# Start-up of the two-layer trunk: conditioning row in PSUM, its ScalarE copy, and the first-layer modulation scales on VectorE

A Trainium2 kernel in raw Bass, reviewed for correctness before it was run.

## The reference

~~~python
import jax, jax.numpy as jnp
from jax import lax
import numpy as np
D_MODEL = 1024
BATCH = 1
SEQ = 512
DEPTH = 2
MIX_WIDTH = D_MODEL
CONV_WIDTH = MIX_WIDTH // 2
CONV_GROUPS = 8
CONV_K = 3
RET_HEADS = 4
RET_WIDTH = MIX_WIDTH - CONV_WIDTH
RET_HEAD_DIM = RET_WIDTH // RET_HEADS
CHUNK = 128
D_FF = 4 * D_MODEL
ROPE_BASE = 10000.0
EPS = 1e-6
N_MOD = 6
IN_SIZES = (CONV_WIDTH, CONV_WIDTH, CONV_WIDTH, RET_WIDTH, RET_WIDTH, RET_WIDTH, RET_WIDTH)
IN_COLS = sum(IN_SIZES)
IN_SPLITS = [int(s) for s in np.cumsum(IN_SIZES)[:-1]]
kernel_name = "hybrid_shortconv_retention_adaln_trunk"
def rms_norm(x, g):
    xf = x.astype(jnp.float32)
    y = xf * lax.rsqrt(jnp.mean(xf * xf, axis=-1, keepdims=True) + EPS)
    return (y * g.astype(jnp.float32)).astype(x.dtype)
def rope_tables(t, d):
    inv_freq = ROPE_BASE ** (-jnp.arange(0, d, 2, dtype=jnp.float32) / d)
    ang = jnp.arange(t, dtype=jnp.float32)[:, None] * inv_freq[None, :]
    return jnp.cos(ang), jnp.sin(ang)
def apply_rope(u, cos, sin):
    half = u.shape[-1] // 2
    u1, u2 = u[..., :half], u[..., half:]
    cs, sn = cos[None, :, None, :], sin[None, :, None, :]
    return jnp.concatenate([u1 * cs - u2 * sn, u1 * sn + u2 * cs], axis=-1)
def short_conv(u, w):
    return lax.conv_general_dilated(
        u, w[:, None, :].astype(u.dtype), window_strides=(1,),
        padding=[(CONV_K - 1, 0)], dimension_numbers=('NWC', 'WIO', 'NWC'),
        feature_group_count=u.shape[-1])
def retention_chunkwise(q, k, v):
    b, t, h, d = q.shape
    n = t // CHUNK
    log_g = jnp.log1p(-jnp.exp2(-5.0 - jnp.arange(h, dtype=jnp.float32)))
    idx = jnp.arange(CHUNK, dtype=jnp.float32)
    diff = idx[:, None] - idx[None, :]
    causal = diff >= 0
    inner_decay = jnp.where(causal[None],
                            jnp.exp(log_g[:, None, None] * jnp.where(causal, diff, 0.0)[None]),
                            0.0)
    xi = jnp.exp(log_g[:, None] * (idx + 1.0)[None])
    zeta = jnp.exp(log_g[:, None] * (CHUNK - 1.0 - idx)[None])
    chunk_decay = jnp.exp(log_g * CHUNK)
    qc = q.reshape(b, n, CHUNK, h, d)
    kc = k.reshape(b, n, CHUNK, h, d)
    vc = v.reshape(b, n, CHUNK, h, d)
    scores = jnp.einsum('bnihd,bnjhd->bnhij', qc, kc) * inner_decay[None, None]
    inner = jnp.einsum('bnhij,bnjhe->bnihe', scores, vc)
    kv = jnp.einsum('bnjhd,bnjhe,hj->nbhde', kc, vc, zeta)
    def step(state, kv_n):
        return state * chunk_decay[None, :, None, None] + kv_n, state
    _, states = lax.scan(step, jnp.zeros((b, h, d, d), jnp.float32), kv)
    cross = jnp.einsum('bnihd,nbhde,hi->bnihe', qc, states, xi)
    return (inner + cross).reshape(b, t, h, d)
def setup_inputs(seed: int = 0) -> dict:
    key = jax.random.key(seed)
    ks = jax.random.split(key, 14)
    f32 = jnp.float32
    x = jax.random.normal(ks[0], (BATCH, SEQ, D_MODEL), f32)
    c = jax.random.normal(ks[1], (BATCH, D_MODEL), f32)
    norm1_g = 1.0 + 0.05 * jax.random.normal(ks[2], (DEPTH, D_MODEL), f32)
    w_in = jax.random.normal(ks[3], (DEPTH, D_MODEL, IN_COLS), f32) * D_MODEL ** -0.5
    conv_w = jax.random.normal(ks[4], (DEPTH, CONV_K, CONV_WIDTH), f32) * CONV_K ** -0.5
    ret_norm_g = 1.0 + 0.05 * jax.random.normal(ks[5], (DEPTH, RET_WIDTH), f32)
    w_out = jax.random.normal(ks[6], (DEPTH, MIX_WIDTH, D_MODEL), f32) * MIX_WIDTH ** -0.5
    norm2_g = 1.0 + 0.05 * jax.random.normal(ks[7], (DEPTH, D_MODEL), f32)
    w_up = jax.random.normal(ks[8], (DEPTH, D_MODEL, D_FF), f32) * D_MODEL ** -0.5
    w_down = jax.random.normal(ks[9], (DEPTH, D_FF, D_MODEL), f32) * D_FF ** -0.5
    w_ada = jax.random.normal(ks[10], (DEPTH, D_MODEL, N_MOD * D_MODEL), f32) * (0.5 * D_MODEL ** -0.5)
    b_ada = 0.02 * jax.random.normal(ks[11], (DEPTH, N_MOD * D_MODEL), f32)
    final_g = 1.0 + 0.05 * jax.random.normal(ks[12], (D_MODEL,), f32)
    return {"x": x, "c": c, "norm1_g": norm1_g, "w_in": w_in, "conv_w": conv_w,
            "ret_norm_g": ret_norm_g, "w_out": w_out, "norm2_g": norm2_g,
            "w_up": w_up, "w_down": w_down, "w_ada": w_ada, "b_ada": b_ada,
            "final_g": final_g}
def reference(x, c, norm1_g, w_in, conv_w, ret_norm_g, w_out, norm2_g,
              w_up, w_down, w_ada, b_ada, final_g):
    b, t, _ = x.shape
    cos, sin = rope_tables(t, RET_HEAD_DIM)
    c_act = jax.nn.silu(c)
    for l in range(DEPTH):
        mod = (c_act @ w_ada[l] + b_ada[l])[:, None, :]
        sh1, sc1, g1, sh2, sc2, g2 = jnp.split(mod, N_MOD, axis=-1)
        h = rms_norm(x, norm1_g[l]) * (1.0 + sc1) + sh1
        proj = h @ w_in[l]
        cb, cc, cu, q, k, v, gr = jnp.split(proj, IN_SPLITS, axis=-1)
        y_conv = cb * short_conv(cc * cu, conv_w[l])
        qh = apply_rope(q.astype(jnp.float32).reshape(b, t, RET_HEADS, RET_HEAD_DIM), cos, sin)
        kh = apply_rope(k.astype(jnp.float32).reshape(b, t, RET_HEADS, RET_HEAD_DIM), cos, sin)
        kh = kh * (RET_HEAD_DIM ** -0.5)
        vh = v.astype(jnp.float32).reshape(b, t, RET_HEADS, RET_HEAD_DIM)
        o = retention_chunkwise(qh, kh, vh)
        mu = jnp.mean(o, axis=-1, keepdims=True)
        var = jnp.mean(jnp.square(o - mu), axis=-1, keepdims=True)
        o = ((o - mu) * lax.rsqrt(var + EPS)).reshape(b, t, RET_WIDTH)
        o = (o * ret_norm_g[l].astype(jnp.float32)).astype(x.dtype)
        y_ret = jax.nn.silu(gr) * o
        mix = jnp.concatenate([y_conv, y_ret], axis=-1) @ w_out[l]
        x = x + g1 * mix
        h2 = rms_norm(x, norm2_g[l]) * (1.0 + sc2) + sh2
        x = x + g2 * (jnp.square(jax.nn.relu(h2 @ w_up[l])) @ w_down[l])
    return rms_norm(x, final_g)
_drawn_inputs = setup_inputs
def setup_inputs(seed=0):
    import zlib
    import numpy as np
    out = dict(_drawn_inputs(seed))
    spreads = {}
    factors = {'ret_norm_g': 5.365}
    for name, (base, spread) in spreads.items():
        noise = np.random.default_rng([zlib.crc32(name.encode()), seed]).standard_normal(out[name].shape)
        drawn = base * np.exp(spread * noise) if base else spread * noise
        out[name] = __import__('jax').numpy.asarray(drawn.astype(out[name].dtype))
    for name, factor in factors.items():
        out[name] = (out[name] * factor).astype(out[name].dtype)
    return out
~~~

## The kernel before

This version failed with a data race:

~~~text
PsumBankConflict: PSUM bank conflict (core 0): DVE READ(ps) and the earlier Activation READ(ps) both use PSUM bank 6, partitions 0-31, and nothing orders them: the earlier instruction is Activation instruction #12 and engine DVE is only synchronized with Activation instructions through #11. Two engines may not access one 2048-byte PSUM bank within the same 32-partition quadrant at the same time, reads included and whether or not their bytes overlap (here partitions 0-127 on Activation and 0-127 on DVE): the bank is one single-ported RAM per partition and the hardware does not arbitrate. On trn2 the NEFF runs to completion and NRT reports TRAINIUM_NC_ERROR_TYPE_PSUM_COLLISION (NRT_EXEC_COMPLETED_WITH_ERR, code 1004), a colliding read can return corrupted data and a colliding Activation or DVE write is mostly dropped; measured for every pairing of a PE write, an Activation read or write and a DVE read or write in one block, clean across quadrants and across banks. Order the two with a semaphore wait, or put them on different banks. (neuron-cc's scheduler fences such pairs, in a pass concourse does not run; Tile serializes the accesses to each PSUM bank.)
Prior Instruction I-3001 : ACT TensorCopy wait:S[c_ps]>=1 out=[dt.float32@c_act_set:[[1024, 128], [1, 512]]] in=[dt.float32@ps_set+3072:[[4096, 128], [1, 512]]]  update:S[c_ready]++1
[cut]
~~~

Parts that the change does not touch are left out, as marked.

~~~python
from contextlib import ExitStack
import concourse.bass as bass
from concourse import mybir
P = 128
D = 1024
T = 512
DEPTH = 2
KT = D // P
HEADS = 4
EPS = 1e-6
SLOTS = 4
UNITS = 100
STEPS = UNITS // SLOTS
MODS = 6 * KT
TOKEN_TILES = T // P
HALVES = (slice(0, T // 2), slice(T // 2, T))
WHOLE = slice(0, T)
HALVES_D = (slice(0, D // 2), slice(D // 2, D))
SQ_MIX, SQ_MLP = 4 + 2 * 4, 6 + 2 * 2
SQ = SQ_MIX + SQ_MLP
FIRST_MODS = 2 * KT
HALF_TILES = 16
SCALES_FIRST = 2
U_V, U_QK, U_HEAD, U_OUT = 0, 4, 12, 28
U_UP = (36, 68)
U_DOWN = (52, 84)
EA_QK, EA_HEAD, EA_UP = 0, 8, (16, 32)
EA = 48
ED_HEAD, ED_OUT, ED_DOWN = 0, 8, (20, 28)
ED = 38
XS_H, XS_Y, XS_H2, XS_U = 0, 16, 24, (40, 56)
XS = 72
C_G1, C_G2, C_CONV, C_RET = 0, 8, 16, 28
PARAMS = 32
# ... lines 35 to 37 left out
ALU = mybir.AluOpType
ACT = mybir.ActivationFunctionType
AX_X = mybir.AxisListType.X
def trunk(nc, xT, c_cols, weights, ada, params, bias, final_g, identity, tables, outT):
    with ExitStack() as ctx:
        def sb(name, shape, dt=F32):
            return ctx.enter_context(nc.sbuf_tensor(name, shape, dt))
        def sem(name):
            return ctx.enter_context(nc.semaphore(name))
# ... lines 47 to 114 left out
        ps = ctx.enter_context(nc.psum_tensor("ps", [P, 8, T], F32))
        S_BANK = (4, 5, 6, 6)
        S_COL = (0, 0, 0, 256)
        S_AT = (0, 512, 896, 1152)
        STAT, RMS, O = 4, 5, 7
        OUT_BANK = ((6, 7, 0, 1), (2, 3, 6, 7))
        QK_BANK = (6, 7, 2, 3)
        DOWN_BANK = ((2, 3), (6, 7))
# ... lines 123 to 132 left out
        consts = sem("consts")
        c_exp, c_step, c_ps, c_ready = sem("c_exp"), sem("c_step"), sem("c_ps"), sem("c_ready")
        w_hi_done = sem("w_hi_done")
        w_lo_done = sem("w_lo_done")
# ... lines 137 to 246 left out
        def _(pe):
# ... lines 248 to 349 left out
            for i in range(2):
                pe.wait_ge(c_step, 4 + i)
                nc.tensor.matmul(ps[:, 6 + i, :], ones[:], ada_raw[:, 0, i * T:(i + 1) * T], start=True, stop=True
                                 ).then_inc(c_ps, 1)
            pe.wait_ge(x_added, KT - 1)
            mean_squares(0, 0, 0, TOKEN_TILES)
            spread(0, 1, WHOLE)
            pe.wait_ge(c_ready, 2)
            pe.wait_ge(mean_ready, 1)
            pe.wait_ge(w_lo_done, 2 * SLOTS)
# ... lines 360 to 467 left out
        def _(act):
# ... lines 469 to 524 left out
            for i in range(2):
                act.wait_ge(c_ps, i + 1)
                nc.scalar.copy(c_act[:, HALVES_D[i]], ps[:, 6 + i, :]).then_inc(c_ready, 1)
            def first_split(j):
                act.wait_ge(w_in[j], 16)
# ... lines 530 to 607 left out
                            nc.scalar.copy(u_hi[:, bass.ds(i * 4 + j, 1), :].rearrange("p a t -> p (a t)"),
                                           buf_b[:, j % 2, :]).then_inc(xs_hi, 1)
                    if half == 0:
                        with act.Fori(0, 4) as i:
                            for j in range(SLOTS):
                                split_hi(l, i + 13, j)
                added = l * SQ + SQ_MIX
                with act.Fori(0, 3) as i:
                    for m in range(2):
                        split_hi(l, i + 21, 2 * m)
                        act.wait_ge(evac_dve, l * ED + i * 2 + (2 + ED_DOWN[1] + m + 1))
                        act.wait_ge(ssum_added, added + i * 2 + m + 1)
                        nc.scalar.activation(buf_a[:, m, :], x[:, bass.ds(i * 2 + m, 1), :].rearrange("p a t -> p (a t)"),
                                             ACT.Square).then_inc(sq_ready, 1)
                        split_hi(l, i + 21, 2 * m + 1)
                def down_square(half, m):
                    act.wait_ge(evac_dve, l * ED + (2 + ED_DOWN[1] + 6 + half * 2 + m + 1))
                    square(added, 6 + half * 2 + m, x[:, 6 + m, HALVES[half]], HALVES[half])
                for m in range(2):
                    down_square(0, m)
                with act.If(l < DEPTH - 1):
                    between(l, 24, l * 2 + 2, 0, lambda j: down_square(1, j // 2) if j % 2 else None)
                with act.If(l > DEPTH - 2):
                    norm_root(l * 2 + 2, 0)
                    down_square(1, 0)
                    down_square(1, 1)
                    norm_root(l * 2 + 2, 1)
        @block.vector
        def _(dve):
            def split_lo(l, step, j):
                dve.wait_ge(w_hi_done, l * UNITS + step * SLOTS + (SLOTS + j + 1))
                nc.vector.tensor_tensor(w_lo[:, j, :], w_raw[:, j, :], w_hi[:, j, :].bitcast(F32), ALU.subtract
                                        ).then_inc(w_lo_done, 1)
            def pe_has(l, u):
                dve.wait_ge(pe_unit, l * UNITS + u + (SLOTS + 1))
            def reduce_ada(use, slot, j, pair):
                dve.wait_ge(ada_in[slot], use * 16 + 16)
                if j == 0:
                    dve.wait_ge(mod_added, pair + KT)
                nc.vector.tensor_tensor_reduce(out=ada_raw[:, slot, :], in0=ada_raw[:, slot, :], in1=c_act[:],
                                               scale=1.0, scalar=0.0, op0=ALU.mult, op1=ALU.add,
                                               accum_out=ada_sum[:, j:j + 1]).then_inc(ada_done, 1)
            def add_bias(pair, col):
                dve.wait_ge(ada_done, pair * 2 + (SLOTS + 2))
                nc.vector.tensor_tensor(mod[:, bass.ds(col, 2)], ada_sum[:],
                                        bia[:, bass.ds(below(pair * 2 + FIRST_MODS, DEPTH * MODS, 2), 2)],
                                        ALU.add).then_inc(mod_added, 1)
            def early_ada(l, b):
                pair = l * (MODS // 2) + b // 2
                reduce_ada(l * (4 if b % SLOTS >= 2 else 20) + b // SLOTS, b % SLOTS, b % 2, pair)
                if b % 2:
                    add_bias(pair, FIRST_MODS + b - 1)
            def ada_pair(l, p, col, j, later=False):
                if isinstance(p, int) and p == 11:
                    reduce_ada(l * 4 + 3, 2 + j, j, l * (MODS // 2) + p)
                else:
                    reduce_ada(l * 20 + p - (4 if later else 3), j, j, l * (MODS // 2) + p)
                if j:
                    add_bias(l * (MODS // 2) + p, col)
            def xs_low(l, i, out, full, hi):
                dve.wait_ge(xs_hi, l * XS + i + 1)
                nc.vector.tensor_tensor(out, full, hi.bitcast(F32), ALU.subtract).then_inc(xs_lo, 1)
            def norm_scale(n, half, tiles=2):
                t0 = half * 2 if tiles == 2 else 0
                dve.wait_ge(norm_std, n * 2 + half)
                nc.vector.reciprocal(rstd[:, t0:t0 + tiles], std[:, t0:t0 + tiles]).then_inc(norm_r, 1)
                dve.wait_ge(norm_r, n * 4 + (half * 2 - 1))
                nc.vector.tensor_tensor(ssum[:, t0 * P:(t0 + tiles) * P].rearrange("p (a b) -> p a b", b=P),
                                        ident[:].unsqueeze(1).to_broadcast([P, tiles, P]),
                                        rstd[:, t0:t0 + tiles].unsqueeze(2).to_broadcast([P, tiles, P]), ALU.mult
                                        ).then_inc(norm_r, 1)
            def norm_gain(n, which, scale, g):
                nc.vector.scalar_tensor_tensor(out=gm[:, which, :], in0=scale, scalar=1.0, in1=g,
                                               op0=ALU.add, op1=ALU.mult).then_inc(gm_ready, 1)
            def product(xs, n, which, half, k):
                if k == 0:
                    dve.wait_ge(gm_ready, n + (KT - 1) + 1)
                    dve.wait_ge(rinv_ps, n * 2 + half)
                if k >= 4:
                    dve.wait_ge(xs_lo, xs + (half * KT + k - 3))
                at = HALVES[half]
                nc.vector.scalar_tensor_tensor(out=ring[k % 4][:, at], in0=x[:, k, at], scalar=gm[:, which, k:k + 1],
                                               in1=rinv[:, at], op0=ALU.mult, op1=ALU.mult).then_inc(xr_ready, 1)
            def low(xs, which, half, k):
                shift = 2 * k if which == 0 else M_SH2 + k
                at = HALVES[half]
                dve.wait_ge(xs_hi, xs + (half * KT + k + 1))
                nc.vector.scalar_tensor_tensor(out=h_lo[:, k, at], in0=ring[k % 4][:, at],
                                               scalar=mod[:, shift:shift + 1], in1=h_hi[:, k, at].bitcast(F32),
                                               op0=ALU.add, op1=ALU.subtract).then_inc(xs_lo, 1)
            def between(l, step, xs, n, which, rest):
                def tiles(half, *ks):
                    for k in ks:
                        if k < KT:
                            product(xs, n, which, half, k)
                        if k:
                            low(xs, which, half, k - 1)
                rest(0)
                norm_scale(n, 0)
                split_lo(l, step, 0)
                tiles(0, 0, 1)
                rest(1)
                tiles(0, 2, 3, 4)
                rest(2)
                tiles(0, 5, 6)
                rest(3)
                tiles(0, 7, 8)
                dve.wait_ge(w_lo_done, l * UNITS + (step * SLOTS + 2 * SLOTS + 2))
                split_lo(l, step, 2)
                split_lo(l, step, 3)
                norm_scale(n, 1)
                tiles(1, *range(KT + 1))
            def final(half):
                at = HALVES[half]
                dve.wait_ge(rinv_ps, 4 * DEPTH + half)
                for k in range(KT):
                    nc.vector.scalar_tensor_tensor(out=x[:, k, at], in0=x[:, k, at], scalar=fin_g[:, k:k + 1],
                                                   in1=rinv[:, at], op0=ALU.mult, op1=ALU.mult).then_inc(out_ready, 1)
            def qk_low(l, h):
                dve.wait_ge(qk_hi_done, l * HEADS + h + 1)
                nc.vector.tensor_tensor(q_lo[:], qkT[:, bass.ds(h * 2, 1), :].rearrange("p a t -> p (a t)"),
                                        q_hi[:].bitcast(F32), ALU.subtract)
                nc.vector.tensor_tensor(k_lo[:], qkT[:, bass.ds(h * 2 + 1, 1), :].rearrange("p a t -> p (a t)"),
                                        k_hi[:].bitcast(F32), ALU.subtract).then_inc(qk_split, 1)
            def center_v(l, i, t):
                if t < 3:
                    dve.wait_ge(v_ready, l * 3 + (t + 1))
                else:
                    pe_has(l, U_V + 3)
                dve.wait_ge(v_centered, l * TOKEN_TILES + (i + 1))
                vp = ps[:, t, :].rearrange("p (h e) -> p h e", e=P)
                nc.vector.tensor_reduce(vsum[:], vp, AX_X, ALU.add).then_inc(v_summed, 1)
                dve.wait_ge(v_summed, l * TOKEN_TILES + (i + 1))
                nc.vector.scalar_tensor_tensor(
                    out=v_tok[:, :, t * P:(t + 1) * P], in0=vsum[:].unsqueeze(2).to_broadcast([P, HEADS, P]),
                    scalar=-1.0 / P, in1=vp, op0=ALU.mult, op1=ALU.add).then_inc(v_centered, 1)
            def residual(m, bank, gate_col, at=WHOLE):
                xm = x[:, bass.ds(m, 1), at].rearrange("p a t -> p (a t)")
                nc.vector.scalar_tensor_tensor(out=xm, in0=ps[:, bank, at], scalar=mod[:, bass.ds(m + gate_col, 1)],
                                               in1=xm, op0=ALU.mult, op1=ALU.add).then_inc(evac_dve, 1)
            dve.sem_inc(w_lo_done, SLOTS)
            dve.sem_inc(ada_done, SLOTS)
            dve.sem_inc(evac_dve, 2)
            dve.sem_inc(mod_added, KT)
            for s in (v_centered, o_read, conv_step):
                dve.sem_inc(s, 1)
            nc.vector.memset(eps[:], EPS)
            nc.vector.memset(z[:], 0.0)
            nc.vector.memset(mean_d[:], 1.0 / D)
            nc.vector.memset(ones[:], 1.0).then_inc(consts, 1)
            dve.wait_ge(c_exp, 1)
            nc.vector.tensor_scalar(c_col[:, 1, :], c_col[:, 1, :], 1.0, None, ALU.add).then_inc(c_step, 1)
            dve.wait_ge(c_step, 1)
            nc.vector.reciprocal(c_col[:, 1, :], c_col[:, 1, :]).then_inc(c_step, 1)
            dve.wait_ge(c_step, 2)
            nc.vector.tensor_tensor(c_col[:, 1, :], c_col[:, 0, :], c_col[:, 1, :], ALU.mult).then_inc(c_step, 1)
            dve.wait_ge(c_step, 3)
            for i in range(2):
                at = slice(i * TOKEN_TILES, (i + 1) * TOKEN_TILES)
                nc.vector.tensor_tensor(ada_raw[:, 0, HALVES_D[i]].rearrange("p (a b) -> p a b", b=P),
                                        ident[:].unsqueeze(1).to_broadcast([P, KT // 2, P]),
                                        c_col[:, 1, at].unsqueeze(2).to_broadcast([P, KT // 2, P]), ALU.mult
                                        ).then_inc(c_step, 1)
            for m in range(1, KT):
                dve.wait_ge(x_squared, m + 1)
                if m > 1:
                    dve.wait_ge(x_added, m - 1)
                nc.vector.tensor_tensor(ssum[:], ssum[:], squared[m % 4], ALU.add
                                        ).then_inc(x_added, 1)
            def first_scale(k):
                dve.wait_ge(sc_in[k], 16)
                nc.vector.tensor_tensor_reduce(out=arena[:, 2 * k + 1, :], in0=arena[:, 2 * k + 1, :], in1=c_row,
                                               scale=1.0, scalar=0.0, op0=ALU.mult, op1=ALU.add,
                                               accum_out=sc_sum[:, k:k + 1]).then_inc(sc_summed, 1)
            def first_gain(k):
                dve.wait_ge(sc_summed, k + 2)
                nc.vector.tensor_scalar(gm[:, 0, k:k + 1], sc_sum[:, k:k + 1], sc_bias[:, k:k + 1],
                                        par[:, C_G1 + k:C_G1 + k + 1], ALU.add, ALU.mult).then_inc(gm_ready, 1)
            def first_product(k):
                if k == 0:
                    dve.wait_ge(rinv_ps, 1)
                dve.wait_ge(gm_ready, k + 1)
                nc.vector.scalar_tensor_tensor(out=xr, in0=x[:, k, :], scalar=gm[:, 0, k:k + 1],
                                               in1=rinv, op0=ALU.mult, op1=ALU.mult).then_inc(xr_ready, 1)
            def first_low(k):
                dve.wait_ge(xs_hi, 2 * k + 2)
                nc.vector.scalar_tensor_tensor(out=h_lo[:, k, :], in0=xr, scalar=mod[:, 2 * k:2 * k + 1],
                                               in1=h_hi[:, k, :].bitcast(F32), op0=ALU.add, op1=ALU.subtract
                                               ).then_inc(xs_lo, 2)
            def first_split(j):
                dve.wait_ge(w_hi_done, j + 1)
                nc.vector.tensor_tensor(w_lo[:, j, :], w_raw[:, j, :], w_hi[:, j, :].bitcast(F32), ALU.subtract
                                        ).then_inc(w_lo_done, 1)
            def first_norm():
                dve.wait_ge(norm_std, 1)
                nc.vector.reciprocal(rstd[:], std[:]).then_inc(norm_r, 1)
                dve.wait_ge(norm_r, 1)
                for t in range(TOKEN_TILES):
                    mm = nc.vector.tensor_scalar(ssum[:, t * P:(t + 1) * P], ident[:], rstd[:, t:t + 1], None, ALU.mult)
                mm.then_inc(norm_r, 1)
            dve.wait_ge(c_ps, 2)
            first_scale(0)
            dve.wait_ge(par_in, 48)
            nc.vector.tensor_scalar(sc_bias[:], bia[:, 1:2 * KT:2], 1.0, None, ALU.add).then_inc(sc_summed, 1)
            first_norm()
            first_scale(1)
            first_gain(0)
            first_gain(1)
            first_split(0)
            first_split(3)
            for k in range(KT):
                first_product(k)
                if k + 2 < KT:
                    first_scale(k + 2)
                    first_gain(k + 2)
                first_low(k)
            with dve.Fori(0, DEPTH) as l:
                split_lo(l, 0, 0)
                split_lo(l, 0, 1)
                for i in range(2):
                    center_v(l, i, 2 + i)
                    split_lo(l, 0, 2 + i)
                center_v(l, 2, 0)
                center_v(l, 3, 1)
                for j in range(SLOTS):
                    early_ada(l, j)
                for j in range(SLOTS):
                    split_lo(l, 1, j)
                    early_ada(l, 4 + j)
                for j in range(SLOTS):
                    split_lo(l, 2, j)
                    if j == 2:
                        qk_low(l, 0)
                    early_ada(l, 8 + j)
                dve.wait_ge(decay_in, 16)
                with dve.Fori(0, HEADS) as h:
                    n = l * HEADS + h
                    for jt in range(TOKEN_TILES):
                        if jt != 3:
                            dve.wait_ge(s_ps, n * 3 + (jt + 1))
                        w = T - jt * P
                        nc.vector.tensor_tensor(s_T[:, S_AT[jt]:S_AT[jt] + w],
                                                ps[:, S_BANK[jt], S_COL[jt]:S_COL[jt] + w],
                                                decay[:, bass.ds(h, 1), 0:w].rearrange("p a t -> p (a t)"), ALU.mult
                                                ).then_inc(s_ready, 1)
                    split_lo(l, h + 3, 0)
                    ada_pair(l, h + 6, h * 2 + (FIRST_MODS + 12), 0)
                    split_lo(l, h + 3, 1)
                    ada_pair(l, h + 6, h * 2 + (FIRST_MODS + 12), 1)
                    dve.wait_ge(osq_hi_done, n + 1)
                    nc.vector.tensor_tensor(osq_lo[:], buf_a[:, 0, :], osq_hi[:].bitcast(F32), ALU.subtract
                                            ).then_inc(osq_split, 1)
                    pe_has(l, h * 4 + (U_HEAD + 2))
                    dve.wait_ge(evac_act, l * EA + h * 2 + (EA_HEAD + 2))
                    dve.wait_ge(conv_step, n * 3 + 1)
                    nc.vector.tensor_tensor(z[:, 2:T + 2], ps[:, 2, :], cc, ALU.mult).then_inc(evac_dve, 1)
                    split_lo(l, h + 3, 2)
                    tap = [par[:, bass.ds(l * PARAMS + h * 3 + (C_CONV + t), 1)] for t in range(3)]
                    dve.wait_ge(evac_dve, l * ED + h * 2 + (2 + ED_HEAD + 1))
                    dve.wait_ge(xs_lo, l * XS + h * 2 + XS_Y)
                    nc.vector.tensor_scalar(conv, z[:, 0:T], tap[0], None, ALU.mult).then_inc(conv_step, 1)
                    for t in (1, 2):
                        dve.wait_ge(conv_step, n * 3 + (t + 1))
                        nc.vector.scalar_tensor_tensor(out=conv, in0=z[:, t:t + T], scalar=tap[t], in1=conv,
                                                       op0=ALU.mult, op1=ALU.add).then_inc(conv_step, 1)
                    dve.wait_ge(var_ps, n + 1)
                    nc.vector.scalar_tensor_tensor(out=buf_b[:, 1, :], in0=ps[:, O, :],
                                                   scalar=par[:, bass.ds(l * PARAMS + h + C_RET, 1)], in1=gr[:],
                                                   op0=ALU.mult, op1=ALU.mult).then_inc(o_read, 1)
                    dve.wait_ge(std_ready, n + 2)
                    nc.vector.scalar_tensor_tensor(out=egr[:], in0=egr[:], scalar=1.0, in1=buf_a[:, 1, :],
                                                   op0=ALU.add, op1=ALU.mult).then_inc(gate_step, 1)
                    with dve.If(h < HEADS - 1):
                        qk_low(l, below(h + 1, HEADS))
                    dve.wait_ge(gate_step, n * 3 + 1)
                    nc.vector.reciprocal(buf_b[:, 0, :], egr[:]).then_inc(gate_step, 1)
                    pe_has(l, h * 4 + (U_HEAD + 3))
                    dve.wait_ge(conv_step, n * 3 + 4)
                    nc.vector.tensor_tensor(conv, ps[:, 3, :], conv, ALU.mult).then_inc(evac_dve, 1)
                    dve.wait_ge(gate_step, n * 3 + 2)
                    nc.vector.tensor_tensor(buf_b[:, 1, :], buf_b[:, 1, :], buf_b[:, 0, :], ALU.mult
                                            ).then_inc(gate_step, 1)
                    xs_low(l, h * 2 + XS_Y, y_lo[:, bass.ds(h * 2, 1), :].rearrange("p a t -> p (a t)"), conv,
                           y_hi[:, bass.ds(h * 2, 1), :].rearrange("p a t -> p (a t)"))
                    xs_low(l, h * 2 + (XS_Y + 1), y_lo[:, bass.ds(h * 2 + 1, 1), :].rearrange("p a t -> p (a t)"),
                           buf_b[:, 1, :], y_hi[:, bass.ds(h * 2 + 1, 1), :].rearrange("p a t -> p (a t)"))
                    split_lo(l, h + 3, 3)
                for j in range(SLOTS):
                    ada_pair(l, 10 + j // 2, FIRST_MODS + 20 + j // 2 * 2, j % 2)
                dve.wait_ge(mod_added, l * 24 + 12)
                for j in range(SLOTS):
                    pe_has(l, U_OUT + j)
                    residual(j, j, M_GATE1)
                    split_lo(l, 7, j)
                def out_rest(j):
                    pe_has(l, U_OUT + SLOTS + j)
                    residual(SLOTS + j, OUT_BANK[1][j], M_GATE1, HALVES[1])
                for j in range(SLOTS):
                    dve.wait_ge(pe_half, l * 6 + j + 1)
                    residual(SLOTS + j, OUT_BANK[0][j], M_GATE1, HALVES[0])
                dve.wait_ge(mod_added, l * 24 + 20)
                norm_gain(l * 2 + 1, 1, mod[:, M_SC2:M_SC2 + KT], par[:, bass.ds(l * PARAMS + C_G2, KT)])
                between(l, 8, l * XS + XS_H2, l * 2 + 1, 1, out_rest)
                for half in range(2):
                    with dve.Fori(0, 4) as i:
                        for j in range(SLOTS):
                            split_lo(l, i + (9 + 8 * half), j)
                            ub = bass.ds(i * 4 + j, 1)
                            xs_low(l, i * 4 + (XS_U[half] + j), u_lo[:, ub, :].rearrange("p a t -> p (a t)"),
                                   buf_b[:, j % 2, :], u_hi[:, ub, :].rearrange("p a t -> p (a t)"))
                            if half == 0 and j < 2:
                                ada_pair(l, i + 12, i * 2 + M_GATE2, j, later=True)
                        if half:
                            with dve.If(l < DEPTH - 1):
                                for j in range(2):
                                    ada_pair(l, i + 20, i * 2 + KT, j, later=True)
                    if half == 0:
                        with dve.Fori(0, 4) as i:
                            for m in range(2):
                                split_lo(l, i + 13, 2 * m)
                                pe_has(l, i * 4 + (U_DOWN[0] + 2 * m + 1))
                                dve.wait_ge(mod_added, l * 24 + 24)
                                residual(i * 2 + m, 2 + m, M_GATE2)
                                split_lo(l, i + 13, 2 * m + 1)
                            with dve.If(l < DEPTH - 1):
                                for j in range(2):
                                    ada_pair(l, i + 16, i * 2, j, later=True)
                    else:
                        with dve.Fori(0, 3) as i:
                            for m in range(2):
                                split_lo(l, i + 21, 2 * m)
                                pe_has(l, i * 4 + (U_DOWN[1] + 2 * m + 1))
                                residual(i * 2 + m, 2 + m, M_GATE2)
                                split_lo(l, i + 21, 2 * m + 1)
                        with dve.If(l < DEPTH - 1):
                            dve.wait_ge(mod_added, l * 24 + 32)
                            norm_gain(l * 2 + 2, 0, mod[:, 1:2 * KT:2],
                                      par[:, bass.ds(below(l * PARAMS + PARAMS + C_G1, DEPTH * PARAMS, KT), KT)])
                        def down_rest(j):
                            if j % 2:
                                m = j // 2
                                pe_has(l, U_DOWN[1] + 13 + 2 * m)
                                residual(6 + m, DOWN_BANK[1][m], M_GATE2, HALVES[1])
                        for m in range(2):
                            dve.wait_ge(pe_half, l * 6 + (SLOTS + m + 1))
                            residual(6 + m, DOWN_BANK[0][m], M_GATE2, HALVES[0])
                        with dve.If(l < DEPTH - 1):
                            between(l, 24, l * XS + XS, l * 2 + 2, 0, down_rest)
                        with dve.If(l > DEPTH - 2):
                            norm_scale(l * 2 + 2, 0)
                            down_rest(1)
                            final(0)
                            down_rest(3)
                            norm_scale(l * 2 + 2, 1)
                            final(1)
        @block.gpsimd
        def _(pool):
            def clear_sum(n):
                pool.wait_ge(rinv_ps, n * 2 - 1)
                zero = z[:, 0:1].to_broadcast([P, T])
                nc.gpsimd.tensor_tensor(ssum[:], zero, zero, ALU.add).then_inc(ssum_clear, 1)
            def add_square(n, added, s, slot, at=WHOLE):
                pool.wait_ge(sq_ready, added + s + 1)
                pool.wait_ge(ssum_clear, n)
                pool.wait_ge(ssum_added, added + s + 2)
                nc.gpsimd.tensor_tensor(ssum[:, at], ssum[:, at], buf_a[:, slot, at], ALU.add).then_inc(ssum_added, 1)
            def split_lo(l, step, j):
                pool.wait_ge(w_hi_done, l * UNITS + step * SLOTS + (SLOTS + j + 1))
                nc.gpsimd.tensor_tensor(w_lo[:, j, :], w_raw[:, j, :], w_hi[:, j, :].bitcast(F32), ALU.subtract
                                        ).then_inc(w_lo_done, 1)
            pool.sem_inc(ssum_added, 2)
            pool.sem_inc(rope_done, 2)
            for j in (1, 2):
                pool.wait_ge(w_hi_done, j + 1)
                nc.gpsimd.tensor_tensor(w_lo[:, j, :], w_raw[:, j, :], w_hi[:, j, :].bitcast(F32), ALU.subtract
                                        ).then_inc(w_lo_done, 1)
            pool.wait_ge(c_ready, 2)
            for k in range(KT):
                pool.wait_ge(sh_in[k], 16)
                nc.gpsimd.tensor_tensor(arena[:, 2 * k, :], arena[:, 2 * k, :], c_act[:], ALU.mult
                                        ).then_inc(sh_product, 1)
            pool.wait_ge(rope_in, 16)
            with pool.Fori(0, DEPTH) as l:
                def current(h, n, roped):
                    zero = z[:, 0:1].to_broadcast([P, T])
                    pool.wait_ge(rope_done, l * 8 + roped)
                    pool.wait_ge(o_ps, n + 1)
                    nc.gpsimd.tensor_tensor(k_last[:], qkT[:, bass.ds(h * 2 + 1, 1), 3 * P:T].rearrange("p a t -> p (a t)"),
                                            z[:, 0:1].to_broadcast([P, P]), ALU.add)
                    pool.wait_ge(v_centered, n + 2)
                    nc.gpsimd.tensor_tensor(v_cur[:], v_tok[:, bass.ds(h, 1), :].rearrange("p a t -> p (a t)"),
                                            zero, ALU.add).then_inc(cur_ready, 1)
                for j in range(2 * SLOTS):
                    a, b = buf_a[:, j % 2, :], buf_b[:, j % 2, :]
                    pool.wait_ge(evac_act, l * EA + (EA_QK + j + 1))
                    nc.gpsimd.tensor_tensor(a, a, cos, ALU.mult)
                    nc.gpsimd.tensor_tensor(b, b, sin, ALU.mult).then_inc(rope_step, 1)
                    pool.wait_ge(rope_step, l * 8 + (j + 1))
                    nc.gpsimd.tensor_tensor(qkT[:, j, :], a, b, ALU.add).then_inc(rope_done, 1)
                    if j == 5:
                        current(0, l * HEADS, 4)
# ... lines 1009 to 1076 left out
def kernel(x, c, norm1_g, w_in, conv_w, ret_norm_g, w_out, norm2_g, w_up, w_down, w_ada, b_ada, final_g):
# ... lines 1078 to 1100 left out
    aps = {k: nc.dram_tensor(k, v.shape, mybir.dt.from_np(v.dtype), kind="ExternalInput").ap()
           for k, v in arrays.items()}
    outT = nc.dram_tensor("outT", (KT, P, T), F32, kind="ExternalOutput").ap()
# ... lines 1104 to 1107 left out
~~~

## The change

The kernel computes a two-layer hybrid convolution and retention trunk with AdaLN modulation in raw Bass, with semaphores placed by hand. At start-up VectorE builds silu(c), TensorE broadcasts it across partitions into PSUM banks 6 and 7, and ScalarE copies it to `c_act` in SBUF. VectorE then forms the first layer's scale sums from `c_row`, while GpSimd multiplies the shift weights by `c_act`. The change moves VectorE's start on those sums to ScalarE's completion count, so that the two engines take turns on the two banks.

~~~diff
--- before.py
+++ after.py
@@ -804,9 +804,9 @@
                 dve.wait_ge(norm_r, 1)
                 for t in range(TOKEN_TILES):
                     mm = nc.vector.tensor_scalar(ssum[:, t * P:(t + 1) * P], ident[:], rstd[:, t:t + 1], None, ALU.mult)
                 mm.then_inc(norm_r, 1)
-            dve.wait_ge(c_ps, 2)
+            dve.wait_ge(c_ready, 2)
             first_scale(0)
             dve.wait_ge(par_in, 48)
             nc.vector.tensor_scalar(sc_bias[:], bia[:, 1:2 * KT:2], 1.0, None, ALU.add).then_inc(sc_summed, 1)
             first_norm()
~~~

## The check

The check is the build for the chip, then a run in the instruction-level simulator with its race detector on. The run must end, and the outputs must be finite and agree with the reference within bounds. The ways it can end:

A. it passes
B. a data race: two accesses to the same memory (SBUF, PSUM or DRAM) that nothing orders, a PSUM bank conflict among them
C. a semaphore race: a wait that different increments can meet, or an increment or clear that is not ordered with a wait and can change what the wait sees
D. deadlock or hang: instructions wait on each other for ever, whether the build finds the cycle, the simulator stops, or the run times out
E. NaN or inf turns up in an output or on the way
F. wrong values: finite, but they differ from the reference by more than the check allows
G. a read of memory that was never written or still holds another tile's data, or an access out of bounds
H. the build refuses the kernel: no space, an operand or instruction that the hardware rules do not allow, or a check of the builder such as low-precision accumulation
I. the chip stops the program with an error

## The review, before the run

**Least trusted place: PSUM banks 6 and 7 at start-up.** The writer is TensorE, with `ps[:, 6 + i, :]` and `.then_inc(c_ps, 1)`. The first reader is ScalarE: `nc.scalar.copy(c_act[:, HALVES_D[i]], ps[:, 6 + i, :]).then_inc(c_ready, 1)`. The second reader is VectorE, in `first_scale`, through `in1=c_row`. The definition of `c_row` is not shown, but the earlier report has VectorE reading bank 6 of `ps`, which fits a view over banks 6 and 7.

The Trainium skill's PSUM page says that two engines on one bank and quadrant collide even when both only read. The old `c_ps` wait ordered VectorE after TensorE only, so it could overlap the copies.

**ScalarE before VectorE.** `c_ready` rises only at the two copies in the shown code, once each. `dve.wait_ge(c_ready, 2)` therefore needs both copies complete, which covers bank 6 and bank 7. A count of 1 would have left bank 7 open.

**TensorE before VectorE.** The direct `c_ps` wait is gone, but each copy sits behind `act.wait_ge(c_ps, i + 1)`. Two completed copies imply two completed matmuls. Read-after-write holds through ScalarE, provided that the detector carries order transitively.

**Later sums.** `first_scale(1)` through `first_scale(7)` follow the same wait in VectorE program order. In this phase ScalarE has to read bank 4 (`STAT`), and VectorE reads `rinv`, apparently bank 5. No shown ScalarE instruction returns to banks 6 or 7 until the QK evacuation.

**Reuse of banks 6 and 7.** The next TensorE writes there should be `QK_BANK = (6, 7, 2, 3)`, after the V units in banks 0 to 3. TensorE waits `c_ready` 2 itself, which closes ScalarE's reads. For VectorE's reads, V needs `h_lo` for all eight k. `first_low(7)` comes after `first_scale(7)`, which is issued in the k = 5 trip. A TensorE wait for the last `xs_lo` count, 16, therefore covers every `c_row` read. That wait lies in the cut lines, and it is the remaining doubt.

**Deadlock.** The copies need `c_ps`, which needs `c_step` 4 and 5. VectorE raises these before its x-square loop and before the new wait. The earlier report has ScalarE's first copy issued as instruction #12. The second follows directly with `c_ps` 2, the count VectorE had already waited for. Nothing between them needs VectorE's later work, so `c_ready` reaches 2. TensorE's `spread` needs `norm_r`, which comes after the new wait, but both c matmuls precede it.

**Semaphore counts.**
- `c_ready`: one incrementing engine, maximum 2, and all visible waiters ask for 2. Safe.
- `sc_summed`: scale 0 gives 1, the bias gives 2 and scale 1 gives 3. `first_gain(k)` waits k + 2 and is met exactly. Safe.
- `gm_ready`: eight first gains, and `first_product(k)` waits k + 1. The next norm waits 9, after one `norm_gain`. Safe.
- `norm_r`: 2 after `first_norm`, then waits of 3 and 5 for n = 1. Safe.
- `x_added`: seven additions, and TensorE waits 7. Safe.

**Other buffers.** GpSimd reads `c_act` behind its own `pool.wait_ge(c_ready, 2)`. It works on even arena rows, while VectorE works on odd rows, each behind its own DMA semaphore. `xr` is a single buffer, but `first_low(k)` waits for ScalarE's `xs_hi` before the next product overwrites it.

**Operands and numerics.** `first_scale` takes one PSUM input and one SBUF input, which is allowed. The values are the same as before; only the start moves. No shape, dtype or address changes.

What remains is another unordered pair later on, which the earlier run stopped too soon to show.

Chances: A 0.81, B 0.10, C 0.02, D 0.02, E 0.01, F 0.02, G 0.01, H 0.005, I 0.005.

Forecast: A.

## The result

The version failed with a data race.

~~~text
RaceCondition: Single-core race (core 0)
WRITE(ps) without proper synchronization with prior op READ(ps) which is DVE instruction #35, but this WRITE is only synchronized with DVE instructions through #33.
Prior Instruction I-4159 : DVE TensorScalarPtr out=[dt.float32r@h_lo_set:[[4096, 128], [1, 512]]] in=[dt.float32@ps_set+2048:[[4096, 128], [1, 512]], dt.float32@mod_set:[[48, 128], [1, 1]], dt.float32@h_hi_set:[[4096, 128], [1, 512]]] op0=AluOpType.add reverse0=False op1=AluOpType.subtract reverse1=False apply_transpose=False is_tensor_scalar_addr=False is_scalar_tensor_tensor=True is_tensor_tensor_scan=False negate_second_output=False  update:S[xs_lo]+=2
Current Instruction I-4161 : DVE TensorScalarPtr wait:S[gm_ready]>=2 out=[dt.float32@ps_set+2048:[[4096, 128], [1, 512]]] in=[dt.float32@x_set+512:[[4096, 128], [1, 512]], dt.float32@gm_set+1:[[16, 128], [1, 1]], dt.float32@ps_set+2560:[[4096, 128], [1, 512]]] op0=AluOpType.mult reverse0=False op1=AluOpType.mult reverse1=False apply_transpose=False is_tensor_scalar_addr=False is_scalar_tensor_tensor=True is_tensor_tensor_scan=False negate_second_output=False  update:S[xr_ready]++1
~~~

## The repair

A later version passed the same check. Against the failing version:

~~~diff
--- before.py
+++ after.py
@@ -780,18 +780,20 @@
                                                scale=1.0, scalar=0.0, op0=ALU.mult, op1=ALU.add,
                                                accum_out=sc_sum[:, k:k + 1]).then_inc(sc_summed, 1)
             def first_gain(k):
                 dve.wait_ge(sc_summed, k + 2)
                 nc.vector.tensor_scalar(gm[:, 0, k:k + 1], sc_sum[:, k:k + 1], sc_bias[:, k:k + 1],
                                         par[:, C_G1 + k:C_G1 + k + 1], ALU.add, ALU.mult).then_inc(gm_ready, 1)
             def first_product(k):
                 if k == 0:
                     dve.wait_ge(rinv_ps, 1)
+                else:
+                    dve.wait_ge(xs_lo, 2 * k)
                 dve.wait_ge(gm_ready, k + 1)
                 nc.vector.scalar_tensor_tensor(out=xr, in0=x[:, k, :], scalar=gm[:, 0, k:k + 1],
                                                in1=rinv, op0=ALU.mult, op1=ALU.mult).then_inc(xr_ready, 1)
             def first_low(k):
                 dve.wait_ge(xs_hi, 2 * k + 2)
                 nc.vector.scalar_tensor_tensor(out=h_lo[:, k, :], in0=xr, scalar=mod[:, 2 * k:2 * k + 1],
                                                in1=h_hi[:, k, :].bitcast(F32), op0=ALU.add, op1=ALU.subtract
                                                ).then_inc(xs_lo, 2)
             def first_split(j):
~~~

## Why

**The fault.** The run stopped in the first-layer loop, at a write-after-read on VectorE's scratch row `xr`. `first_low(k)` reads `xr`, and the next trip's `first_product(k + 1)` overwrites it. Nothing makes that write wait until the read has completed.

**Which instructions.** The message identifies them by their operands.
- The prior instruction writes `h_lo_set` at offset 0 from `ps_set+2048`, with `mod_set` at offset 0 and `xs_lo` += 2. That is `first_low(0)`.
- The current instruction reads `x_set+512` and `gm_set+1`, and waits `gm_ready` >= 2. That is `first_product(1)`.
- A bank holds 512 fp32 values, so offset 2048 is bank 4, which is `xr`. Offset 2560 is bank 5, which is `rinv`.

**Why "through #33".** The VectorE order is `first_product(0)`, `first_scale(2)`, `first_gain(2)`, `first_low(0)`, `first_product(1)`.

Four waits or counts matter here.
- `first_gain(2)` waits `sc_summed` >= 4. Scale 0, the bias, scale 1 and scale 2 bring it to 4, so VectorE knows that `first_scale(2)` is complete.
- Immediately after come `first_gain(2)`, #34, and `first_low(0)`, #35. Counting from the first memset gives these numbers if each `tensor_tensor_reduce` counts as two instructions, which is an inference.
- `first_low(0)` waits `xs_hi` >= 2. This appears to order it after ScalarE's use of `xr`, whose code is cut, but says nothing of its own completion.
- `first_product(1)` waits only `gm_ready` >= 2, met by `first_gain(1)`, which is older than #33.

So #35 is still unconfirmed when the write is issued. The missing order is the same at all seven steps from one trip to the next. The tool reported the first; the other six are not run.

**What the change had to do with it.** The changed line did not create this pair, because `first_product` and `first_low` are the same in both versions. The earlier run stopped on the conflict in bank 6, between ScalarE's copy and a VectorE read. With `dve.wait_ge(c_ready, 2)` VectorE got past `first_scale(0)`, `first_scale(1)` and `first_scale(2)`, and the older gap came into view.

**The repair.** Its one hunk adds an `else` branch with `dve.wait_ge(xs_lo, 2 * k)` to `first_product`. Each `first_low` adds 2 to `xs_lo` on completion, and no earlier increment of it is shown. A count of 2k therefore means that `first_low(0)` to `first_low(k - 1)` are complete: 2 before trip 1 and 14 before trip 7.

The wait cannot hang on VectorE's own order, because `first_low(k - 1)` stands before `first_product(k)` in the same stream. The later wait `l * XS + h * 2 + XS_Y`, which is 16 for l = 0 and h = 0, fits eight increments of 2.

This cures the missing order, because it waits on the completion of the very instruction that reads `xr`. Both added lines belong to the cure. The diff does not touch the `c_ready` wait, and the repaired version passed with it in place.

**Not settled.** Whether the values would have been wrong without the wait is not shown, since the run stopped at the race.

## On a chip

Nothing shown settles whether a chip would be harmed. The Trainium skill's "VectorE: DVE Perf Modes" page measures stale data for a same-engine read-after-write with no semaphore, but gives no measurement for a later write overtaking an earlier read, which is the case here. The checker's objection is certain; damage on silicon is not.

## The review in hindsight

The wrong step is: "`xr` is a single buffer, but `first_low(k)` waits for ScalarE's `xs_hi` before the next product overwrites it." That wait holds back the start of `first_low(k)` and, as far as the printed code shows, closes ScalarE's read of `xr`. The review took it to close VectorE's own read as well, and so assumed that program order on one engine finishes a read before the next write.

The printed code showed the gap. `first_low` signals completion on `xs_lo`, and `first_product` never waits on it; for k > 0 its only wait is `gm_ready`. The general `product` has the missing wait for its four-row ring: `if k >= 4:` followed by `dve.wait_ge(xs_lo, xs + (half * KT + k - 3))`. Its count reaches exactly the `low` that last read that row. `center_v` likewise waits on `v_centered` before it writes `vsum` again.

The findings on the changed line held: the conflict on bank 6 did not return. The closing remark allowed for "another unordered pair later on" and gave B 0.10, but the review had already marked the buffer in question safe.

## What to carry to other kernels

When one engine reads a scratch buffer and the same engine overwrites it in the next trip, look for what makes that write wait until the read has completed, such as a wait on the reader's own completion semaphore. A wait in front of the reader does not supply it. Where a kernel has a general path and a special first path, compare their waits buffer by buffer: on a first pass a ring of four needs that order from the fifth trip, a single buffer from the second, and a later pass over the same buffer needs it from its first trip. When a change repairs the first race reported, review the code that the earlier run never reached as if it were new.
